# A change to a kernel

A Trainium2 kernel in raw Bass. Each change is traced through the code before it is run; then its result is given, and at the end why.

## The inputs

From the reference program:

~~~python
D_MODEL = 1024
BATCH = 1
SEQ = 256
DEPTH = 1
D_MIX = D_MODEL
MLA_HEADS = 8
MLA_NOPE = 64
MLA_ROPE = 32
MLA_V = 64
MLA_Q_RANK = 384
MLA_KV_RANK = 256
ROPE_BASE = 10000.0
MOBA_HEADS = 8
MOBA_HEAD_DIM = 64
MOBA_BLOCK = 256
MOBA_TOPK = 3
Q_BLOCK = 128
D_FF = 2816
FFN_RES = 0.5
EPS = 1e-6
NEG_INF = -1e30
IN_SPLITS = (MLA_Q_RANK, MLA_KV_RANK, MLA_ROPE,
             MOBA_HEADS * MOBA_HEAD_DIM, MOBA_HEADS * MOBA_HEAD_DIM, MOBA_HEADS * MOBA_HEAD_DIM)
D_IN = sum(IN_SPLITS)
D_CAT = MLA_HEADS * MLA_V + MOBA_HEADS * MOBA_HEAD_DIM
DEPTH_2 = 2
CHUNK = 64
N_MIXERS = 4
NORM_EPS = 1e-6
PLE_DIM = 256
SSD_D_INNER = 2 * D_MODEL
SSD_HEAD_DIM = 64
SSD_HEADS = SSD_D_INNER // SSD_HEAD_DIM
SSD_GROUPS = 4
SSD_HEADS_PER_GROUP = SSD_HEADS // SSD_GROUPS
SSD_STATE = 128
SSD_CONV = 4
SSD_CONV_DIM = SSD_D_INNER + 2 * SSD_GROUPS * SSD_STATE
SSD_IN_DIM = SSD_D_INNER + SSD_CONV_DIM + SSD_HEADS
RET_HEADS = 4
RET_QK_DIM = D_MODEL // RET_HEADS
DIFF_HEADS = 8
def setup_inputs(seed=0):
    out = dict(first_inputs(seed))
    for name, value in second_inputs(seed + 1).items():
        if name != "x":
            out[name + "_2"] = value
    return out
def setup_inputs(seed=0):
    import zlib
    import numpy as np
    out = dict(_drawn_inputs(seed))
    spreads = {}
    factors = {'ffn1_norm': 4.05,
     'mix_norm': 4.4,
     'mla_q_norm': 8.0,
     'mla_kv_norm': 8.0,
     'ffn2_norm': 5.013,
     'ffn_norm_2': 5.385,
     'ple_norm_2': 5.606,
     'ret_norm_2': 3.23}
    for name, (base, spread) in spreads.items():
        noise = np.random.default_rng([zlib.crc32(name.encode()), seed]).standard_normal(out[name].shape)
        drawn = base * np.exp(spread * noise) if base else spread * noise
        out[name] = __import__('jax').numpy.asarray(drawn.astype(out[name].dtype))
    for name, factor in factors.items():
        out[name] = (out[name] * factor).astype(out[name].dtype)
    return out
~~~

## The kernel

This version passes the check below. Parts that the changes do not touch are left out, as marked.

~~~python
from contextlib import ExitStack
import numpy as np
import concourse.bass as bass
from concourse import mybir
ALU = mybir.AluOpType
ACT = mybir.ActivationFunctionType
AX_X = mybir.AxisListType.X
F32 = mybir.dt.float32
F32R = mybir.dt.float32r
I32 = mybir.dt.int32
U32 = mybir.dt.uint32
P = 128
S = 256
NT = S // P
D = 1024
KD = D // P
# ... lines 17 to 19 left out
BANK = 512
FF = 2816
PAIRS = FF // (2 * P)
# ... lines 23 to 25 left out
AHEAD = 2
Q_RANK, KV_RANK, ROPE, HALF = 384, 256, 32, 16
NOPE, VD, HD, HEADS = 64, 64, 64, 8
QK = NOPE + ROPE
# ... lines 30 to 34 left out
SSD_HEADS, SSD_GROUPS, SSD_P = 32, 4, 64
HEADS_OF_GROUP = SSD_HEADS // SSD_GROUPS
SSD_RING = 4
TURN_BANKS = ((0, 1, 6, 7, 2, 3, 4, 5), (4, 5, 6, 7, 0, 1, 2, 3))
CONV_DIM = DI + 2 * SSD_GROUPS * P
CONV_PAIRS = CONV_DIM // (2 * P)
X_PAIRS = DI // (2 * P)
GROUP = DI // SSD_GROUPS
# ... lines 43 to 54 left out
PEER_HEADS, KEYS, TOPK = 8, 128, 16
# ... lines 56 to 62 left out
C_MASKT = C_MASK + TRI
C_INV = C_MASKT + TRI
C_IOTA = C_INV + HALF
C_END = C_IOTA + TOPK
R_DECAY = 0
R_COS = R_DECAY + RET_HEADS * TRI
R_SIN = R_COS + S
R_END = R_SIN + S
V_QN, V_KVN, V_DTB, V_ALOG, V_SKIP, V_END = 0, 384, 640, 672, 704, 736
# ... lines 72 to 77 stand in the diff
U_MIX = 3 + 4 + 2 + 2 + 1 + 4
U_SSD = 1 + CONV_PAIRS + 8 + 8
U_PEER = 1 + 8
U_PLE = 4 + 1
U_RET = 8 + 8 + 8 + 8
A_FFN1 = 0
A_MIX = A_FFN1 + U_FFN
A_FFN2 = A_MIX + U_MIX
A_SSD = A_FFN2 + U_FFN
A_PEER0 = A_SSD + U_SSD
A_PLE0 = A_PEER0 + U_PEER
A_RET = A_PLE0 + U_PLE
A_PEER1 = A_RET + U_RET
A_PLE1 = A_PEER1 + U_PEER
UNITS = A_PLE1 + U_PLE
WHOLE = (A_PEER0, A_PEER1)
SPLIT_UNITS = [u for u in range(UNITS) if u not in WHOLE]
SPLIT_NO = {u: i for i, u in enumerate(SPLIT_UNITS)}
def shape_constants():
    c = np.zeros((P, C_END), np.float32)
# ... lines 98 to 122 left out
def build(nc, x, pos_row, pos_col, consts_d, ret_consts_d, vecs_d, gains_d, gain_cols_d, wide_d, units_d, conv_d, pt_d, uv0, uv1, out):
    with ExitStack() as ctx:
        def sb(name, shape, dt=F32):
            return ctx.enter_context(nc.sbuf_tensor(name, shape, dt))
        def sem(name):
            return ctx.enter_context(nc.semaphore(name))
# ... lines 129 to 132 left out
        bank = [ctx.enter_context(nc.psum_tensor(f"bank{i}", [P, BANK], F32)) for i in range(8)]
        h = sb("h", [P, NT, D])
        xn = sb("xn", [P, NT, D])
        xT = (sb("xT_hi", [P, KD, S], F32R),
# ... lines 137 to 143 left out
        consts = sb("consts", [P, C_END])
# ... lines 145 to 160 left out
        zeros = consts[:, C_MASKT + P:C_MASKT + 2 * P]
# ... lines 162 to 194 left out
        at_k = at[0]
# ... lines 196 to 266 left out
        ple_gate = region(at, "ple_gate", NT, D)
        ple_mul = region(at, "ple_mul", NT, D)
# ... lines 269 to 295 left out
        lw_used = sem("lw_used")
# ... lines 297 to 301 left out
        act_order = sem("act_order")
        h_ready = sem("h_ready")
        squared = sem("squared")
        mean_ready = sem("mean_ready")
# ... lines 306 to 311 stand in the diff
        h_product = sem("h_product")
        hT_high = sem("hT_high")
        hT_ready = sem("hT_ready")
        ang_ready = sem("ang_ready")
# ... lines 316 to 356 left out
        conv_done = sem("conv_done")
# ... lines 358 to 367 left out
        e_ready = sem("e_ready")
# ... lines 369 to 400 left out
        pg_ready = sem("pg_ready")
# ... lines 402 to 404 left out
        def wait_h(eng, n, t):
            if n == N_FFN1:
                eng.wait_ge(x_loaded[t], 16)
            elif n == N_SSD:
                eng.wait_ge(normed, 2 * N_FINAL1 + t + 1)
            else:
                eng.wait_ge(h_ready, 2 * (H_OF[n] - 1) + t + 1)
# ... lines 412 to 414 left out
        def _(sp):
# ... lines 416 to 422 left out
            with sp.Fori(0, turns_of_ring - 1) as i:
                for e in range(RING):
                    sp.wait_ge(lw_used, RING * i + (e + 1))
                    load_unit(RING * i + (RING + e), e)
            for u in range(turns_of_ring * RING, UNITS):
                sp.wait_ge(lw_used, u - RING + 1)
                load_unit(u, u % RING)
            for t in range(NT):
                sp.wait_ge(normed, 2 * N_FINAL + t + 1)
# ... lines 432 to 434 left out
        def _(pool):
            def gathers(layer):
                table = (uv0, uv1)[layer]
                done = layer * ROWS * TOPK
                with pool.Fori(0, ROWS // 2) as i:
                    for par in range(2):
                        pool.wait_ge(expert_ready, i * 2 + (layer * (ROWS + 1) + par + 1))
                        for k in range(TOPK):
                            slot = k % SLOTS
                            pool.wait_ge(slot_free, i * (2 * TOPK) + (done + SLOTS * layer + par * TOPK + k + 1))
                            pool.sem_inc(gather_turn, 1)
                            nc.gpsimd.indirect_dma_start(
# ... lines 447 to 452 stand in the diff
            for t in range(NT):
                nc.gpsimd.tensor_tensor(
                    y[:, t, :].rearrange("p (h c) -> p h c", c=SSD_P), xs[:, t, :].rearrange("p (h c) -> p h c", c=SSD_P),
                    vecs[:, V_SKIP:V_SKIP + SSD_HEADS].unsqueeze(2).to_broadcast([P, SSD_HEADS, SSD_P]),
# ... lines 457 to 461 left out
        def peer_rows(eng, tile, rows):
            first = tile * PEER_HEADS
            if tile == 0:
                rows(first, 0, LATE_HEADS)
                first += 2
            with eng.Fori(0, ((tile + 1) * PEER_HEADS - first) // 2) as i:
                rows(first, i, {})
        def ffn_bodies(eng, body):
            peeled = (PAIRS - 1) % 4
# ... lines 471 to 476 left out
        def _(act):
            n_act = [0]
            def link(ins):
                n_act[0] += 1
                ins.then_inc(act_order, 1)
                act.wait_ge(act_order, n_act[0])
# ... lines 483 to 485 left out
            def high_part(u, i=0):
                no = SPLIT_NO[u]
                act.wait_ge(lw_loaded[u % RING], i * (12 // RING * 16) + 16 * (u // RING + 1))
                if no >= HIGHS:
                    act.wait_ge(lw_used, i * 12 + (SPLIT_UNITS[no - HIGHS] + 1))
                copy(w_hi[:, no % HIGHS, :], lw[:, u % RING, :]).then_inc(hi_ready, 1)
            def split(last):
                for u in range(units_split[0], min(last, UNITS)):
                    if u not in WHOLE:
                        high_part(u)
                units_split[0] = max(units_split[0], min(last, UNITS))
            def multiplied(n, ahead=AHEAD):
                split(n + ahead)
                act.wait_ge(lw_used, n)
# ... lines 500 to 503 left out
            def norm(n, ahead=0):
                if n != N_FFN1:
                    square_root_table(n)
                for t in range(NT):
                    wait_h(act, n, t)
                    nc.scalar.activation(xn[:, t, :], h[:, t, :], ACT.Square, accum_out=ss[:, t:t + 1]).then_inc(squared, 1)
                    act.wait_ge(mean_ready, NT * n + t + 1)
                    nc.scalar.activation(rt[:, t:t + 1], ms[:, t:t + 1], ACT.Sqrt).then_inc(root_ready, 1)
                split(ahead)
                if n == N_FFN1:
                    act.wait_ge(gain_col_loaded, 16)
                    act.wait_ge(consts_loaded, 16)
                if n in T_OF:
                    for b in range(4):
                        act.wait_ge(turned, 4 * T_OF[n] + b + 1)
                        for e in range(2):
                            k = 2 * b + e
                            ins = nc.scalar.activation(xT[0][:, k, :], bank[TURN_BANK[n] + b][:, e * S:(e + 1) * S], ACT.Identity,
                                                       scale=gain_col[:, T_OF[n], k:k + 1])
                        ins.then_inc(xT_act, 1)
            def ffn(f):
                first = (A_FFN1, A_FFN2)[f]
                def silu(j, i=0):
                    act.wait_ge(lw_used, i * 12 + (first + (3 * j + 1 if j else 2)))
                    for ft in range(2):
                        nc.scalar.activation(sg[:, j % 2, ft, :], bank[2 * (j % 2) + ft][:, 0:S], ACT.Silu).then_inc(silu_done, 1)
# ... lines 530 to 542 left out
            def angles():
                act.wait_ge(ang_ready, 1)
                nc.scalar.activation(sin[:, :, :], ang[:, :, :], ACT.Sin)
                nc.scalar.activation(cos[:, :, :], ang[:, :, :], ACT.Sin, scale=0.5).then_inc(sin_ready, 1)
            def attention():
# ... lines 548 to 575 left out
                for t in range(NT):
                    for c in range(2):
                        src = bank[(0, 1, 3, 4)[2 * t + c]][:, :].rearrange("p (h c) -> p h c", c=NOPE + VD)
                        copy(kf[:, t, 4 * c:4 * c + 4, 0:NOPE], src[:, :, 0:NOPE]).then_inc(kv_act, 1)
                        copy(vv[:, t, 4 * c:4 * c + 4, :], src[:, :, NOPE:]).then_inc(kv_act, 1)
# ... lines 581 to 604 left out
                for b in range(4):
                    act.wait_ge(catT_done, b + 1)
                    copy(xT[0][:, 2 * b:2 * b + 2, :], bank[b][:, :].rearrange("p (k s) -> p k s", s=S)).then_inc(catT_act, 1)
# ... lines 608 to 611 left out
            def group_turn(m):
                dst = (yT, roT)[m]
                for i in range(8):
                    act.wait_ge(yT_done, 8 * m + i + 1)
                    copy(dst[0][:, 2 * i:2 * i + 2, :], bank[TURN_BANKS[m][i]][:, :].rearrange("p (k s) -> p k s", s=S)).then_inc(yT_act, 1)
# ... lines 617 to 619 left out
            def ssd():
# ... lines 621 to 623 left out
                copy(dt_turned[0:SSD_HEADS, :], bank[6][0:SSD_HEADS, 0:S]).then_inc(dt_moved, 1)
                act.wait_ge(dt_abs, 1)
                nc.scalar.activation(dts[:, 2], dts[:, 1], ACT.Exp, scale=-1.0).then_inc(dt_exp, 1)
                act.wait_ge(dt_one, 1)
                nc.scalar.activation(dts[:, 4], dts[:, 3], ACT.Ln).then_inc(dt_log, 1)
                def first_tap(i):
# ... lines 630 to 634 left out
                    for e in range(2):
                        c = 2 * i + e
                        nc.scalar.activation(conv_acc[:, i % 2, e, :], bank[i % 4][:, e * S:(e + 1) * S], ACT.Identity,
                                             bias=conv[:, c, 4:5], scale=conv[:, c, 3:4]).then_inc(conv_first, 1)
                def conv_silu(i):
                    act.wait_ge(conv_done, i + 1)
# ... lines 641 to 660 left out
                def decay_of(i):
# ... lines 662 to 668 left out
                    ins.then_inc(e_ready, 1)
                def gate(c):
                    act.wait_ge(lw_used, A_SSD + 1 + CONV_PAIRS + 2 * (c + 1))
                    for t in range(NT):
                        copy(z[:, t, c * BANK:(c + 1) * BANK], bank[6 + t][:, :]).then_inc(z_ready, 1)
                def silu(c):
                    act.wait_ge(z_ready, NT * (c + 1))
                    for t in range(NT):
                        part = z[:, t, c * BANK:(c + 1) * BANK]
                        nc.scalar.activation(part, part, ACT.Silu).then_inc(z_gated, 1)
# ... lines 679 to 705 left out
            def retention():
                for c in range(4):
                    multiplied(A_RET + 8 + 2 * (c + 1))
                    copy(rv[:, 0, c * BANK:(c + 1) * BANK], bank[4 + 2 * (c % 2)][:, :]).then_inc(rv_act, 1)
# ... lines 710 to 715 left out
                def silu(i):
                    for t in range(NT):
                        nc.scalar.activation(rgate[:, t, i * BANK:(i + 1) * BANK], bank[2 * (i % 2) + t][:, :], ACT.Silu).then_inc(rg_ready, 1)
# ... lines 719 to 729 left out
                act.wait_ge(lw_used, A_RET + 24)
                silu(RET_HEADS - 1)
                group_turn(1)
            def peer_keys(layer):
                first = (A_PEER0, A_PEER1)[layer]
                act.wait_ge(lw_loaded[first % RING], 16 * (first // RING + 1))
                act.wait_ge(lw_used, first)
                copy(wide[:, :], lw[:, first % RING, :]).then_inc(lw_used, 1)
                act.dma_start(pt_whole, pt_d[:, layer]).then_inc(pt_loaded, 16)
            def peer(layer):
                first = (A_PEER0, A_PEER1)[layer]
# ... lines 741 to 745 left out
                def scores(i):
                    act.wait_ge(score_done, 8 * layer + i + 1)
                    src = bank[6 + i % 2][:, :].rearrange("p (t k) -> p t k", t=NT)
                    for t in ((slice(0, NT),) if i < 7 else (slice(0, 1), slice(1, 2))):
                        dst = score[:, 0:ROWS, :].rearrange("p (t r) k -> p t r k", t=NT)[:, t, i, :]
                        copy(dst, src[:, t, :]).then_inc(score_act, 1)
# ... lines 752 to 761 left out
                def two_rows(row, i, late):
                    for par in range(2):
                        for k in range(TOPK):
                            if (par, k) in late:
                                split(first + 1 + late[par, k] + 1)
# ... lines 767 to 776 left out
                for tile in range(NT):
                    peer_rows(act, tile, two_rows)
                    if tile == 0:
                        split((A_PLE0, A_PLE1)[layer] + HIGHS)
                        act.wait_ge(pt_loaded, 16 * (layer + 1))
                        copy(pT[0], pt_whole).then_inc(pT_high, 1)
            def ple(layer):
                if layer == 0:
# ... lines 785 to 803 stand in the diff
            norm(N_FFN2)
            ffn(1)
            norm(N_FINAL1)
            norm(N_SSD)
            load_gain(N_PEER1)
            ssd()
            norm(N_PEER0)
# ... lines 811 to 813 left out
            norm(N_PLE0)
            ple(0)
            norm(N_RET)
            retention()
            norm(N_PEER1)
            peer_keys(1)
            peer(1)
            norm(N_PLE1)
            ple(1)
            norm(N_FINAL)
        @block.vector
        def _(dve):
            n_dve = [0]
            V = nc.vector
            def link(ins):
                n_dve[0] += 1
                ins.then_inc(dve_order, 1)
                dve.wait_ge(dve_order, n_dve[0])
# ... lines 832 to 837 left out
            def split(last):
                for u in range(units_split[0], min(last, UNITS)):
                    if u not in WHOLE:
                        low_part(u)
                units_split[0] = max(units_split[0], min(last, UNITS))
            def multiplied(n):
                split(n + AHEAD)
                dve.wait_ge(lw_used, n)
# ... lines 846 to 848 left out
            def norm(n, ahead=0):
                for t in range(NT):
                    dve.wait_ge(squared, NT * n + t + 1)
                    V.tensor_scalar(ms[:, t:t + 1], ss[:, t:t + 1], 1.0 / D, EPS, ALU.mult, ALU.add).then_inc(mean_ready, 1)
                    dve.wait_ge(root_ready, NT * n + t + 1)
                    link(V.reciprocal(rs[:, t:t + 1], rt[:, t:t + 1]))
                    if n in T_OF:
                        V.tensor_scalar(xn[:, t, :], h[:, t, :], rs[:, t:t + 1], None, ALU.mult).then_inc(normed, 1)
                    else:
                        dst = h if n == N_FINAL1 else xn
                        if t == 0:
                            wait_gain(dve, n)
                        V.scalar_tensor_tensor(dst[:, t, :], h[:, t, :], rs[:, t:t + 1], gain[:, ROW_OF[n] % 2, :],
                                               ALU.mult, ALU.mult).then_inc(normed, 1)
                split(ahead)
                if n in T_OF:
                    if n == N_FFN1:
                        dve.wait_ge(gain_col_loaded, 16)
                    for b in range(4):
                        dve.wait_ge(xT_act, 4 * T_OF[n] + b + 1)
                        for e in range(2):
                            k = 2 * b + e
                            ins = V.scalar_tensor_tensor(xT[1][:, k, :], bank[TURN_BANK[n] + b][:, e * S:(e + 1) * S], gain_col[:, T_OF[n], k:k + 1],
                                                         xT[0][:, k, :].bitcast(F32), ALU.mult, ALU.subtract)
                        ins.then_inc(xT_dve, 1)
            def row_gain(n):
# ... lines 875 to 877 left out
                link(ins)
            def add_to_h(sources, scale=None, last=True):
                for i, (b, t, c) in enumerate(sources):
                    part = h[:, t, c:c + BANK]
                    if scale is None:
                        ins = V.tensor_tensor(part, bank[b][:, :], part, ALU.add)
                    else:
# ... lines 885 to 890 stand in the diff
                    pairs = PAIRS * f + j
                    for ft in range(2):
                        dve.wait_ge(silu_done, i * 8 + (2 * pairs + ft + 1))
                        if ft == 0 and pairs:
                            dve.wait_ge(hT_ready, i * 4 + pairs)
                        V.tensor_tensor(h_full[:, ft, :], sg[:, j % 2, ft, :], bank[2 * (j % 2) + ft][:, S:2 * S],
# ... lines 897 to 901 left out
                def body(j, i):
                    u = first + 3 * j + 2
# ... lines 904 to 907 left out
                split(first + 4)
                hidden(0)
                split(first + 5)
                if f == 0:
# ... lines 912 to 919 stand in the diff
                V.tensor_scalar(pos_hi_i[:, :], pos_i[:, :], 16, None, ALU.arith_shift_right)
                link(V.tensor_copy(posf[:, :], pos_i[:, S:]))
                V.tensor_copy(pos_hi[:, :], pos_hi_i[:, :])
                link(V.tensor_scalar(pos_i[:, :], pos_i[:, :], 0xffff, None, ALU.bitwise_and))
                link(V.tensor_copy(pos_lo[:, :], pos_i[:, :]))
                spans = ((0, 0, P), (1, P, S))
                for t, a, n in spans:
                    link(V.tensor_scalar(far[:, a:a + n], pos_hi[:, 0:n], pos_hi[:, S + t:S + t + 1], 65536.0, ALU.subtract, ALU.mult))
                    link(V.scalar_tensor_tensor(dist[:, a:a + n], pos_lo[:, 0:n], pos_lo[:, S + t:S + t + 1], far[:, a:a + n],
                                                ALU.subtract, ALU.add))
                link(V.scalar_tensor_tensor(dist[:, :], dist[:, :], -1.0, dist[:, :], ALU.mult, ALU.max))
                for t in range(NT):
                    link(V.tensor_scalar(ang[:, t, :], inv_freq, posf[:, t:t + 1], None, ALU.mult))
                link(V.tensor_scalar(turns[:, :, :], ang[:, :, :], float(1 / (2 * np.pi)), 12582912.0, ALU.mult, ALU.add))
                link(V.tensor_scalar(turns[:, :, :], turns[:, :, :], -12582912.0, None, ALU.add))
                parts = (6.25, 0.03125, 31.0 / 16384.0)
                for part in parts + (float(2 * np.pi - sum(parts)),):
                    link(V.scalar_tensor_tensor(ang[:, :, :], turns[:, :, :], -part, ang[:, :, :], ALU.mult, ALU.add))
# ... lines 938 to 955 left out
            def attention():
# ... lines 957 to 973 left out
                for i, n in enumerate((2, 2, 1)):
                    dve.wait_ge(cT_act, i + 1)
                    low_of(cT, slice(2 * i, 2 * i + n), bank[2 + i][:, 0:n * S]).then_inc(cT_dve, 1)
# ... lines 977 to 998 left out
                for g in range(2 * HEADS):
# ... lines 1000 to 1003 left out
                    if g >= HEADS:
                        bias = nbias[:, g % SOFT_RING, :]
                        link(V.scalar_tensor_tensor(bias, dist[:, :], -(2.0 ** -(g - HEADS + 1)), mask, ALU.mult, ALU.add))
# ... lines 1007 to 1009 left out
                    scale = float(np.float32(QK ** -0.5)) if g < HEADS else HD ** -0.5
                    slot = g % SOFT_RING
                    V.scalar_tensor_tensor(sbias[:, slot, :], bank[g % 2][:, 0:TRI], scale, bias, ALU.mult, ALU.add).then_inc(s_read, 1)
# ... lines 1013 to 1016 left out
                        normalise(0)
                normalise(1)
                for b in range(4):
# ... lines 1020 to 1028 stand in the diff
            def group_norm(m, g, src, gate):
                dve.wait_ge(grp_root, 4 * m + g + 1)
                link(V.reciprocal(grs[:, :, g:g + 1], grt[:, :, g:g + 1]))
                if g == 0:
                    dve.wait_ge(wide_loaded, 16 * (m + 1))
                for t in range(NT):
                    part = src[:, t, g * GROUP:(g + 1) * GROUP]
                    ins = V.scalar_tensor_tensor(part, part, grs[:, t, g:g + 1], wide[:, g * GROUP:(g + 1) * GROUP], ALU.mult, ALU.mult)
                    if gate is not None:
                        link(ins)
                        ins = V.tensor_tensor(part, part, gate[:, t, g * GROUP:(g + 1) * GROUP], ALU.mult)
                    ins.then_inc(grp_ready, 1)
            def group_out(m, src, gate=None):
                dst = (yT, roT)[m]
                def low(g):
                    for i in (2 * g, 2 * g + 1):
                        dve.wait_ge(yT_act, 8 * m + i + 1)
                        low_of(dst, slice(2 * i, 2 * i + 2), bank[TURN_BANKS[m][i]][:, :]).then_inc(yT_dve, 1)
                for g in range(4):
                    if gate is not None:
                        dve.wait_ge(rg_ready, NT * (g + 1))
                    group_norm(m, g, src, gate)
                    if g == 0 and m == 0:
                        group_mean(0, SSD_GROUPS - 1)
                    if g >= 1:
                        low(g - 1)
# ... lines 1055 to 1063 stand in the diff
                dve.wait_ge(dt_back, 1)
                dve.wait_ge(vecs_loaded, 16)
                for t in range(NT):
                    link(V.tensor_tensor(raw[:, t, :], bank[7][:, t * SSD_HEADS:(t + 1) * SSD_HEADS], vecs[:, V_DTB:V_DTB + SSD_HEADS], ALU.add))
# ... lines 1068 to 1071 left out
                link(V.scalar_tensor_tensor(rest, one, -1.0, e, ALU.add, ALU.subtract))
                link(V.reciprocal(inv, one))
                link(V.tensor_tensor(rest, rest, inv, ALU.mult))
                dve.wait_ge(dt_log, 1)
                link(V.tensor_tensor(rest, log, rest, ALU.subtract))
                link(V.scalar_tensor_tensor(dt, raw, 0.0, rest, ALU.max, ALU.add))
                V.scalar_tensor_tensor(a, dt, -1.0, ssd_a[:, :].unsqueeze(1).to_broadcast([P, NT, SSD_HEADS]), ALU.mult, ALU.mult).then_inc(a_ready, 1)
                def cums():
                    dve.wait_ge(cum_done, 1)
                    V.tensor_scalar(ncum, bank[7][:, 0:NT * SSD_HEADS].rearrange("p (t h) -> p t h", t=NT), -1.0, None, ALU.mult)
                    V.tensor_copy(suffix[:, :], bank[7][:, 64:96])
                    hi, lo = (a[0:SSD_HEADS] for a in cumT)
# ... lines 1084 to 1092 left out
                for i in range(CONV_PAIRS):
# ... lines 1094 to 1103 left out
                    ins.then_inc(conv_done, 1)
# ... lines 1105 to 1107 left out
                for t in range(NT):
                    V.tensor_tensor(xdt[:, t, :].rearrange("p (h c) -> p h c", c=SSD_P), xs[:, t, :].rearrange("p (h c) -> p h c", c=SSD_P),
                                    dt[:, t, :].unsqueeze(2).to_broadcast([P, SSD_HEADS, SSD_P]), ALU.mult).then_inc(xdt_ready, 1)
                split(A_SSD + 1 + CONV_PAIRS + AHEAD)
                def gate_y(g, tiles=range(NT)):
# ... lines 1113 to 1116 left out
                    for t in tiles:
                        part = y[:, t, g * GROUP:(g + 1) * GROUP]
                        link(V.tensor_tensor(part, bank[2 + 2 * (g % 2) + t][:, :], part, ALU.add))
                        V.tensor_tensor(part, part, z[:, t, g * GROUP:(g + 1) * GROUP], ALU.mult).then_inc(y_gated, 1)
                for i in range(SSD_HEADS):
                    if i == 0:
                        dve.wait_ge(cb_ready, SSD_GROUPS)
                    dve.wait_ge(e_ready, i + 1)
# ... lines 1125 to 1137 left out
            def retention():
                dve.wait_ge(ret_loaded, 16)
                for i in range(8):
                    multiplied(A_RET + i + 1)
                    src = bank[i % 4][:, :].rearrange("p (e s) -> p e s", s=S)
# ... lines 1143 to 1148 left out
                for c in range(4):
                    multiplied(A_RET + 8 + 2 * (c + 1))
                    V.tensor_copy(rv[:, 1, c * BANK:(c + 1) * BANK], bank[5 + 2 * (c % 2)][:, :]).then_inc(rv_dve, 1)
# ... lines 1152 to 1169 left out
            def peer(layer):
# ... lines 1171 to 1242 left out
                def two_rows(first, i, late):
                    tile = first // PEER_HEADS
                    for par in range(2):
# ... lines 1246 to 1250 left out
                        for k in range(TOPK):
# ... lines 1252 to 1265 left out
                            if (par, k) in late:
                                split(first_unit + 1 + late[par, k] + 1)
                        spread(i * (2 * TOPK) + (row * TOPK + TOPK - 1), par, TOPK - 1)
                for tile in range(NT):
                    peer_rows(dve, tile, two_rows)
                    if tile == 0:
                        split((A_PLE0, A_PLE1)[layer] + HIGHS)
                        dve.wait_ge(pT_high, layer + 1)
                        V.tensor_tensor(pT[1], pt_whole, pT[0].bitcast(F32), ALU.subtract).then_inc(pT_low, 1)
                    dve.wait_ge(slot_free, (layer + 1) * SLOTS + (layer * NT + tile + 1) * PEER_HEADS * TOPK)
                    add_to_h([(2 * tile + c, tile, c * BANK) for c in range(2)])
            def ple(layer):
# ... lines 1278 to 1293 stand in the diff
            norm(N_FFN2)
            ffn(1)
            norm(N_FINAL1)
            norm(N_SSD)
            ssd()
            norm(N_PEER0)
            peer(0)
            norm(N_PLE0)
            ple(0)
            norm(N_RET)
            retention()
            norm(N_PEER1)
            peer(1)
            norm(N_PLE1)
            ple(1)
            norm(N_FINAL)
        @block.tensor
        def _(pe):
            unit = [0]
            def mm(o, lhsT, rhs, start, stop, **more):
                return nc.tensor.matmul(o, lhsT, rhs, start=start, stop=stop, **more)
# ... lines 1315 to 1324 left out
            def product(o, lhsT, rhs, start, stop, **more):
                mm(o, lhsT[0], rhs[0], start, False, **more)
                mm(o, lhsT[0], rhs[1], False, False, **more)
                return mm(o, lhsT[1], rhs[0], False, stop, **more)
            def arrived(k):
                if arriving[0] and k % 2 == 0:
# ... lines 1331 to 1337 stand in the diff
                        for k in range(2):
                            ins = nc.tensor.transpose(bank[TURN_BANK[n] + b][:, k * S + t * P:k * S + (t + 1) * P],
                                                      xn[:, t, (2 * b + k) * P:(2 * b + k + 1) * P], ident)
                        if t == 1:
                            ins.then_inc(turned, 1)
                arriving[0] = (xT_dve, 4 * T_OF[n])
            ALL = slice(None)
            def turned_pair(outs, src, u=None, i=0, units_left=None):
                w = [a.rearrange("p (k n) -> p k n", k=KD) for a in next_unit(u, i)]
                for e in range(2):
                    if e == 1 and units_left is not None:
                        pe.wait_ge(lw_used, units_left)
                    for k in range(KD):
                        if e == 0:
                            arrived(k)
                        ins = product(outs[e], both(w, ALL, k, slice(e * P, (e + 1) * P)), both(src, ALL, k, ALL), k == 0, k == KD - 1)
                arriving[0] = None
                ins.then_inc(lw_used, 1)
            def halves(b):
                return b[:, 0:S], b[:, S:2 * S]
# ... lines 1358 to 1367 stand in the diff
                            ins = product(o, both(src, ALL, at_k + k, slice(t * P, (t + 1) * P)), both(w, ALL, k, slice(a, b)),
                                          at_k + k == 0, at_k + k == K - 1)
                        if k == n - 1:
                            ins.then_inc(lw_used, 1)
                        yield
                    at_k += n
                arriving[0] = None
            def ffn(f):
                first = (A_FFN1, A_FFN2)[f]
                def gate_up(u, j, i=0):
                    for g in range(2):
                        w = [a.rearrange("p (k n) -> p k n", k=KD) for a in next_unit(u + g, i)]
                        for ft in range(2):
                            for k in range(KD):
                                if ft == 0:
                                    arrived(k)
                                ins = product(bank[2 * (j % 2) + ft][:, g * S:(g + 1) * S], both(w, ALL, k, slice(ft * P, (ft + 1) * P)),
                                              both(xT, ALL, k, ALL), k == 0, k == KD - 1)
                        arriving[0] = None
                        ins.then_inc(lw_used, 1)
# ... lines 1388 to 1398 stand in the diff
                    gate_up(u, j, i)
                    down(u + 2, j - 1, i)
                gate_up(first, 0)
                ffn_bodies(pe, body)
                down(first + U_FFN - 1, PAIRS - 1)
                unit[0] = first + U_FFN
            def attention():
                half = LATENT // 2
                rows([(bank[2 * t + c][:, 0:half], t, c * half, (c + 1) * half) for t in range(NT) for c in range(2)],
                     xT, (3, 3, 2), LATENT)
                for i in range(4):
                    turned_pair(halves(bank[4 + i]), xT)
                pe.wait_ge(latent_act, 1)
                pe.wait_ge(latent_dve, 1)
                rows([(bank[t][:, :], t, 0, BANK) for t in range(NT)], xT, (4, 4), BANK)
# ... lines 1414 to 1445 left out
                def scores(g):
# ... lines 1447 to 1450 left out
                    mm(bank[g % 2][:, P:TRI], qh[:, P:S], kh[:, :], True, True).then_inc(s_done, 1)
# ... lines 1452 to 1458 left out
                def values(g):
# ... lines 1460 to 1463 left out
                    mm(o[0], probT[:, g % SOFT_RING, 0:P], v[0], True, True)
                    mm(o[1], probT[:, g % SOFT_RING, P:2 * P], v[0], True, False)
                    mm(o[1], probT[:, g % SOFT_RING, 2 * P:], v[1], False, True).then_inc(pv_done, 1)
# ... lines 1467 to 1473 left out
                for b in range(4):
                    if b % 2 == 0:
                        pe.wait_ge(attn_ready, b + 2)
                    for k in range(2):
                        for t in range(NT):
                            ins = nc.tensor.transpose(bank[b][:, k * S + t * P:k * S + (t + 1) * P], attn[:, t, (2 * b + k) * P:(2 * b + k + 1) * P], ident)
# ... lines 1480 to 1486 stand in the diff
                    if m == 1:
                        pe.wait_ge(ro_ready, NT * RET_HEADS)
                        pe.wait_ge(rg_ready, NT * (g + 1))
                    for i in (2 * g, 2 * g + 1):
                        for k in range(2):
# ... lines 1492 to 1503 stand in the diff
                                next(steps)
                            turn(g)
                    for _ in steps:
                        pass
            def ssd():
                def steps():
                    w = [a[:, 0:KD * SSD_HEADS].rearrange("p (k n) -> p k n", k=KD) for a in next_unit()]
                    for k in range(KD):
                        ins = product(bank[6][0:SSD_HEADS, 0:S], both(w, ALL, k, ALL), both(xT, ALL, k, ALL), k == 0, k == KD - 1)
                    ins.then_inc(lw_used, 1)
                    pe.wait_ge(dt_moved, 1)
                    for t in range(NT):
                        ins = nc.tensor.transpose(bank[7][:, t * SSD_HEADS:(t + 1) * SSD_HEADS], dt_turned[0:SSD_HEADS, t * P:(t + 1) * P],
                                                  ident[0:SSD_HEADS, 0:SSD_HEADS])
                    ins.then_inc(dt_back, 1)
                def cums():
# ... lines 1520 to 1524 left out
                    for t in range(NT):
                        ins = mm(bank[7][0:SSD_HEADS, (t + 1) * P:(t + 2) * P], a[:, t, :], tri, True, True)
# ... lines 1527 to 1536 left out
                for i in range(CONV_PAIRS):
                    if i >= 4:
                        pe.wait_ge(conv_done, i - 3)
                    turned_pair(halves(bank[i % 4]), xT)
                    if i == 0:
                        steps()
                    if i == 4:
# ... lines 1544 to 1550 stand in the diff
                            pe.wait_ge(z_ready, NT * c)
                        yield from row_steps([(bank[6 + t][:, :], t, 0, BANK) for t in range(NT)], xT, (4, 4), BANK)
                gate_steps = gates()
                pe.wait_ge(cum_ready, 1)
                for _ in range(Z_EARLY):
                    next(gate_steps)
                pe.wait_ge(conv_act, CONV_PAIRS)
                pe.wait_ge(xs_ready, X_PAIRS)
                pe.wait_ge(cum_ready, 1)
                for g in range(SSD_GROUPS):
                    B, C = bc[:, g, :], bc[:, SSD_GROUPS + g, :]
                    mm(bank[2 + g][:, 0:S], B[:, 0:P], C, True, True)
                    mm(bank[2 + g][:, S:TRI], B[:, P:S], C[:, P:S], True, True).then_inc(cb_done, 1)
                pe.wait_ge(cb_ready, SSD_GROUPS)
                pe.wait_ge(xdt_ready, NT)
                def segments(i):
                    if i >= 2:
                        pe.wait_ge(e_ready, i - 1)
# ... lines 1569 to 1594 left out
            def retention():
# ... lines 1596 to 1615 left out
                def outputs(i):
# ... lines 1617 to 1623 left out
                    mm(o[1], rsd[:, i % 2, S:], v[1], False, True).then_inc(ro_done, 1)
                for i in range(RET_HEADS):
# ... lines 1626 to 1628 left out
                    steps = row_steps([(bank[2 * (i % 2) + t][:, :], t, 0, BANK) for t in range(NT)], xT, (4, 4), BANK)
# ... lines 1630 to 1640 left out
            def peer(layer):
# ... lines 1642 to 1653 left out
                def two_rows(row, i, late):
                    tile = row // PEER_HEADS
                    for par in range(2):
                        for k in range(TOPK):
                            if (par, k) in late:
                                turned_pair(halves(bank[4 + late[par, k] % 2]), xT)
                            pe.wait_ge(diag_ready, i * (2 * TOPK) + ((layer * ROWS + row + par) * TOPK + k + 1))
                            for c in range(2):
                                ins = mm(bank[2 * tile + c][:, :], diag[:, k % DIAGS, :], rows_uv[:, k % SLOTS, D + c * BANK:D + (c + 1) * BANK],
# ... lines 1663 to 1668 left out
                for tile in range(NT):
                    peer_rows(pe, tile, two_rows)
                    if tile == 0:
                        pe.wait_ge(score_act, 9 * (layer + 1))
                        pe.wait_ge(pT_low, layer + 1)
                        rows([(bank[4 + 2 * c + t][:, :], t, c * BANK, (c + 1) * BANK) for c in range(2) for t in range(NT)], pT, (2,), D)
# ... lines 1675 to 1681 stand in the diff
            norm(N_MIX)
            attention()
            norm(N_FFN2)
            ffn(1)
            norm(N_SSD)
            ssd()
            peer_start(N_PEER0)
            norm(N_PEER0)
            peer(0)
            norm(N_PLE0)
            ple(N_PLE0)
            norm(N_RET)
            retention()
            peer_start(N_PEER1)
            norm(N_PEER1)
            peer(1)
            norm(N_PLE1)
            ple(N_PLE1)
def blocks(w, first, last, step, kts):
    k_tiles = np.asarray(w).reshape(-1, P, w.shape[-1])
    for a in range(first, last, step):
        k = 0
        for n in kts:
            part = k_tiles[k:k + n, :, a:a + step].transpose(1, 0, 2).reshape(P, -1)
# ... lines 1706 to 1776 left out
~~~

## The check

Each version is built for the chip and then run in the instruction-level simulator with its race detector on. The run must end, and the outputs must be finite and agree with the reference within bounds. A version can fail by a data race, a semaphore race, a deadlock, NaN or inf, wrong values, a read of memory that it has not written, or a refusal by the build. The simulator fills memory that was never written with NaN and refuses most reads of bytes that still belong to an earlier tile.

## Change 1, to the kernel above

~~~diff
--- before.py
+++ after.py
@@ -72,6 +72,8 @@
 (N_FFN1, N_MIX, N_FFN2, N_FINAL1, N_SSD, N_PEER0, N_PLE0, N_RET, N_PEER1, N_PLE1, N_FINAL) = range(11)
 T_OF = {n: i for i, n in enumerate((N_FFN1, N_MIX, N_FFN2, N_SSD, N_PEER0, N_PLE0, N_RET, N_PEER1, N_PLE1))}
 ROW_OF = {n: i for i, n in enumerate((N_FINAL1, N_PEER0, N_PEER1, N_FINAL))}
+(E_FFN1, E_MIX, E_FFN2, E_SSD, E_PLE0, E_RET, E_PLE1) = range(7)
+BUSY_BEFORE = {N_FFN1: 0, N_MIX: 6, N_FFN2: 6, N_SSD: 16, N_PEER0: 0, N_PLE0: 4, N_RET: 10, N_PEER1: 0, N_PLE1: 4}
 TURN_BANK = {n: 0 if n in (N_PLE0, N_PLE1) else 4 for n in T_OF}
 H_OF = {N_MIX: 1, N_FFN2: 2, N_FINAL1: 3, N_PEER0: 4, N_PLE0: 5, N_RET: 6, N_PEER1: 7, N_PLE1: 8, N_FINAL: 9}
 U_FFN = 3 * PAIRS
@@ -306,6 +308,7 @@
         root_ready = sem("root_ready")
         normed = sem("normed")
         turned = sem("turned")
+        first_tile = sem("first_tile")
         xT_act = sem("xT_act")
         xT_dve = sem("xT_dve")
         silu_done = sem("silu_done")
@@ -447,6 +450,7 @@
                                 out=rows_uv[:, slot, :], out_offset=None, in_=table,
                                 in_offset=bass.IndirectOffsetOnAxis(ap=expert[par][:, k:k + 1], axis=0),
                             ).then_inc(row_landed[slot], 16)
+            pool.wait_ge(normed, NT)
             nc.gpsimd.dma_start(wide[:, :], wide_d[0].partition_broadcast(P)).then_inc(wide_loaded, 16)
             pool.wait_ge(vecs_loaded, 16)
             pool.wait_ge(xs_ready, X_PAIRS)
@@ -785,19 +789,24 @@
                     act.wait_ge(slot_free, ROWS * TOPK + SLOTS)
                     act.dma_start(ret_consts[:, :], ret_consts_d).then_inc(ret_loaded, 16)
                 for c in range(2):
-                    multiplied((A_PLE0, A_PLE1)[layer] + 1 + 2 * (c + 1))
+                    n = (A_PLE0, A_PLE1)[layer] + 1 + 2 * (c + 1)
+                    split(n + AHEAD)
                     for t in range(NT):
+                        if c == 1 and t == 0:
+                            act.wait_ge(first_tile, (E_PLE0, E_PLE1)[layer] + 1)
+                        else:
+                            act.wait_ge(lw_used, n)
                         nc.scalar.activation(ple_gate[:, t, c * BANK:(c + 1) * BANK], bank[2 * c + t][:, :], ACT.Sigmoid).then_inc(pg_ready, 1)
                 split((A_PLE0, A_PLE1)[layer] + U_PLE + AHEAD)
             act.dma_start(consts[:, :], consts_d).then_inc(consts_loaded, 16)
             act.dma_start(gain_col[:, :, :], gain_cols_d).then_inc(gain_col_loaded, 16)
+            norm(N_FFN1, A_FFN1 + 1)
             act.dma_start(pos_i[:, 0:S], pos_row.partition_broadcast(P)).then_inc(pos_loaded, 16)
             act.dma_start(pos_i[:, S:], pos_col).then_inc(pos_loaded, 16)
             act.dma_start(vecs[:, :], vecs_d.partition_broadcast(P)).then_inc(vecs_loaded, 16)
             act.dma_start(conv[:, :, :], conv_d).then_inc(conv_loaded, 16)
             load_gain(N_FINAL1)
             load_gain(N_PEER0)
-            norm(N_FFN1, A_FFN1 + AHEAD)
             ffn(0)
             norm(N_MIX)
             attention()
@@ -885,6 +894,12 @@
                         ins = V.scalar_tensor_tensor(part, bank[b][:, :], scale, part, ALU.mult, ALU.add)
                     if last and (i + 1 == len(sources) or sources[i + 1][1] != t):
                         ins.then_inc(h_ready, 1)
+            def add_last(end, n, sources, scale=None):
+                split(n + 1)
+                dve.wait_ge(first_tile, end + 1)
+                add_to_h([x for x in sources if x[1] == 0], scale)
+                multiplied(n)
+                add_to_h([x for x in sources if x[1] == 1], scale)
             def ffn(f):
                 first = (A_FFN1, A_FFN2)[f]
                 def hidden(j, i=0):
@@ -912,8 +927,7 @@
                     positions()
                 ffn_bodies(dve, body)
                 units_split[0] = first + U_FFN + 2
-                multiplied(first + U_FFN)
-                add_to_h([(4 + 2 * t + c, t, c * BANK) for t in range(NT) for c in range(2)], 0.5)
+                add_last((E_FFN1, E_FFN2)[f], first + U_FFN, [(4 + 2 * t + c, t, c * BANK) for t in range(NT) for c in range(2)], 0.5)
             def positions():
                 dve.wait_ge(pos_loaded, 32)
                 dve.wait_ge(consts_loaded, 16)
@@ -1020,9 +1034,9 @@
                     dve.wait_ge(catT_act, b + 1)
                     low_of(xT, slice(2 * b, 2 * b + 2), bank[b][:, :]).then_inc(catT_dve, 1)
                 split(A_MIX + 15)
-                for c in range(2):
-                    multiplied(A_FFN2 - 2 * (1 - c))
-                    add_to_h([(4 + 2 * c + t, t, c * BANK) for t in range(NT)], last=c == 1)
+                multiplied(A_FFN2 - 2)
+                add_to_h([(4 + t, t, 0) for t in range(NT)], last=False)
+                add_last(E_MIX, A_FFN2, [(6 + t, t, BANK) for t in range(NT)])
             def group_mean(m, g):
                 dve.wait_ge(grp_squared, 8 * m + 2 * (g + 1))
                 V.tensor_scalar(gms[:, :, g:g + 1], gss[:, :, g:g + 1], 1.0 / GROUP, EPS, ALU.mult, ALU.add).then_inc(grp_mean, 1)
@@ -1055,9 +1069,9 @@
                     if g == 2:
                         split((A_PEER0, A_PEER1)[m] - 8 + HIGHS)
                 low(3)
-                for c in range(2):
-                    multiplied((A_PEER0, A_PEER1)[m] - 4 * (1 - c))
-                    add_to_h([(TURN_BANKS[m][2 * c + t], t, c * BANK) for t in range(NT)], last=c == 1)
+                multiplied((A_PEER0, A_PEER1)[m] - 4)
+                add_to_h([(TURN_BANKS[m][t], t, 0) for t in range(NT)], last=False)
+                add_last((E_SSD, E_RET)[m], (A_PEER0, A_PEER1)[m], [(TURN_BANKS[m][2 + t], t, BANK) for t in range(NT)])
             def ssd():
                 raw, mag, e, one, log, rest, inv, dt, ncum, a = (dts[:, i] for i in range(10))
                 split(A_SSD + 2 + AHEAD)
@@ -1278,16 +1292,14 @@
                 first = (A_PLE0, A_PLE1)[layer]
                 for c in range(2):
                     split(first + U_PLE + c * AHEAD)
-                    dve.wait_ge(pg_ready, 4 * layer + 2 * (c + 1))
                     part = slice(c * BANK, (c + 1) * BANK)
                     for t in range(NT):
-                        ins = V.tensor_tensor(ple_mul[:, t, part], bank[4 + 2 * c + t][:, :], ple_gate[:, t, part], ALU.mult)
-                    link(ins)
-                    for t in range(NT):
+                        dve.wait_ge(pg_ready, 4 * layer + 2 * c + t + 1)
+                        link(V.tensor_tensor(ple_mul[:, t, part], bank[4 + 2 * c + t][:, :], ple_gate[:, t, part], ALU.mult))
                         ins = V.tensor_tensor(h[:, t, part], h[:, t, part], ple_mul[:, t, part], ALU.add)
                         if c == 1:
                             ins.then_inc(h_ready, 1)
-            norm(N_FFN1, A_FFN1 + AHEAD)
+            norm(N_FFN1, A_FFN1 + 1)
             ffn(0)
             norm(N_MIX)
             attention()
@@ -1331,7 +1343,15 @@
                     pe.wait_ge(arriving[0][0], arriving[0][1] + k // 2 + 1)
             def both(parts, *at):
                 return [a[at] for a in parts]
+            def stay_busy(b, products):
+                for _ in range(products):
+                    mm(bank[b][:, 0:S], zeros, consts[:, 0:S], True, True)
             def norm(n):
+                if n in (N_PLE0, N_PLE1):
+                    wait_h(pe, n, 0)
+                if n == N_RET:
+                    pe.wait_ge(pg_ready, 4)
+                stay_busy(2 if n in (N_PEER0, N_PEER1) else 0, BUSY_BEFORE[n])
                 for t in range(NT):
                     pe.wait_ge(normed, 2 * n + t + 1)
                     for b in range(4):
@@ -1358,10 +1378,20 @@
             def rows(*layer):
                 for _ in row_steps(*layer):
                     pass
-            def row_steps(outs, src, kts, width):
+            def row_steps(outs, src, kts, width, by_tile=False):
                 K, at_k = sum(kts), 0
                 for n in kts:
                     w = [a[:, 0:n * width].rearrange("p (k n) -> p k n", n=width) for a in next_unit()]
+                    if by_tile and at_k + n == K:
+                        for o, t, a, b in outs:
+                            for k in range(n):
+                                if t == 0:
+                                    arrived(at_k + k)
+                                ins = product(o, both(src, ALL, at_k + k, slice(t * P, (t + 1) * P)), both(w, ALL, k, slice(a, b)),
+                                              at_k + k == 0, at_k + k == K - 1)
+                            ins.then_inc((first_tile, lw_used)[t], 1)
+                        yield
+                        break
                     for k in range(n):
                         arrived(at_k + k)
                         for o, t, a, b in outs:
@@ -1388,11 +1418,13 @@
                 def down(u, j, i=0):
                     w = [a.rearrange("p (e n) -> p e n", e=2) for a in next_unit(u, i)]
                     pe.wait_ge(hT_ready, i * 4 + (PAIRS * f + j + 1))
-                    for ft in range(2):
-                        for t in range(NT):
+                    for t, ft in ([(t, ft) for ft in range(2) for t in range(NT)] if j < PAIRS - 1 else
+                                  [(t, ft) for t in range(NT) for ft in range(2)]):
                             for c in range(2):
                                 ins = product(bank[4 + 2 * t + c][:, :], both(hT, ALL, j % 2, ft, slice(t * P, (t + 1) * P)),
                                               both(w, ALL, ft, slice(c * BANK, (c + 1) * BANK)), j == 0 and ft == 0, True, skip_group_check=True)
+                            if j == PAIRS - 1 and (t, ft) == (0, 1):
+                                ins.then_inc(first_tile, 1)
                     ins.then_inc(lw_used, 1)
                 def body(j, i):
                     u = first + 3 * j - 1
@@ -1480,7 +1512,7 @@
                     ins.then_inc(catT_done, 1)
                 arriving[0] = (catT_dve, 0)
                 for c in range(2):
-                    rows([(bank[4 + 2 * c + t][:, :], t, 0, BANK) for t in range(NT)], xT, (4, 4), BANK)
+                    rows([(bank[4 + 2 * c + t][:, :], t, 0, BANK) for t in range(NT)], xT, (4, 4), BANK, c == 1)
             def group_out(m, src, srcT):
                 def turn(g):
                     pe.wait_ge(grp_ready, 8 * m + 2 * (g + 1))
@@ -1492,12 +1524,15 @@
                             for t in range(NT):
                                 ins = nc.tensor.transpose(bank[TURN_BANKS[m][i]][:, k * S + t * P:k * S + (t + 1) * P], src[:, t, (2 * i + k) * P:(2 * i + k + 1) * P], ident)
                         ins.then_inc(yT_done, 1)
+                if m == 0:
+                    pe.wait_ge(e_ready, SSD_HEADS)
+                    stay_busy(0, 8)
                 turn(0)
                 turn(1)
                 pe.wait_ge(yT_dve, 8 * m + 2)
                 arriving[0] = (yT_dve, 8 * m)
                 for c in range(2):
-                    steps = row_steps([(bank[TURN_BANKS[m][2 * c + t]][:, :], t, 0, BANK) for t in range(NT)], srcT, (4, 4, 4, 4), BANK)
+                    steps = row_steps([(bank[TURN_BANKS[m][2 * c + t]][:, :], t, 0, BANK) for t in range(NT)], srcT, (4, 4, 4, 4), BANK, c == 1)
                     if c == 0:
                         for g in (2, 3):
                             for _ in range(4):
@@ -1544,7 +1579,6 @@
                         cums()
                     if 2 <= i < X_PAIRS + 2:
                         xs_turn(i - 2)
-                pe.wait_ge(conv_done, CONV_PAIRS)
                 def gates():
                     for c in range(SSD_GROUPS):
                         if c >= 1:
@@ -1675,7 +1709,7 @@
             def ple(n):
                 pe.wait_ge(xT_dve, 4 * T_OF[n] + 2)
                 for c in range(2):
-                    rows([(bank[2 * c + t][:, :], t, 0, BANK) for t in range(NT)], xT, (4, 4), BANK)
+                    rows([(bank[2 * c + t][:, :], t, 0, BANK) for t in range(NT)], xT, (4, 4), BANK, c == 1)
             pe.wait_ge(consts_loaded, 16)
             norm(N_FFN1)
             ffn(0)
~~~

### Trace

1. Hunks in diff order.
 - Constants: `E_*` = 0..6 and `BUSY_BEFORE`.
 - New semaphore `first_tile`.
 - Pool: `wait_ge(normed, NT)` before the `wide` DMA.
 - ACT `ple`: `multiplied` becomes `split` plus a wait per tile, on `first_tile` for c=1, t=0.
 - ACT start: `norm(N_FFN1, A_FFN1 + 1)` precedes the pos, vecs, conv and gain loads.
 - DVE: new `add_last`, used after ffn, attention and `group_out`.
 - DVE `ple`: per-tile `pg_ready` waits. DVE `norm(N_FFN1, A_FFN1 + 1)`.
 - PE: `stay_busy`, with waits before it in `norm`.
 - PE `row_steps(by_tile)`, and the `down` order for the last pair.
 - PE `rows(..., c == 1)` in attention, `group_out` and `ple`.
 - PE `group_out`: waits for `e_ready`, then 8 products into bank 0.
 - PE `ssd`: drops `wait_ge(conv_done, CONV_PAIRS)`.

2. `first_tile` counts. PE executes ffn(0), attention, ffn(1), ssd, ple(0), retention, ple(1). Increments:
 - `down` with j = 10 gives one at `(t, ft) == (0, 1)`.
 - Each `by_tile` call has two outs, t=0 and t=1, and `(first_tile, lw_used)[t]` gives one each.
 The totals are 1..7 in that order, and the waits are `end + 1` with E_FFN1=0, E_MIX=1, E_FFN2=2, E_SSD=3, E_PLE0=4, E_RET=5, E_PLE1=6. They match. Only PE increments it, so no foreign increment can satisfy a wait.

3. Does `lw_used` still get one increment per unit? In the last block of `by_tile`, tile 1's last product increments it, and `break` skips the ordinary loop. `arriving[0] = None` still runs after the loop. The start flag `at_k + k == 0` is false because at_k is 4 or 12. The two outs are separate banks, so regrouping by tile changes no accumulation. It yields once rather than four times, but `group_out` counts `next(steps)` only for c == 0, whose flag is False. Closed.

4. `down` inside the hardware loop: (PAIRS-1) % 4 = 10 % 4 = 2, so bodies 1 and 2 are peeled and the loop holds j = 3..6, passing j-1 = 2..5. All are below 10, so the reordered branch occurs only in `down(first + U_FFN - 1, PAIRS - 1)`. There the order is (0,0),(0,1),(1,0),(1,1). Banks 4 and 5 finish before the increment on the (0,1), c=1 product. Matmuls complete in program order according to the Trainium skill's TensorE page, so bank 4 is finished too. DVE then reads 4 and 5 while PE writes 6 and 7, so no bank is shared.

5. The other early reads:
 - attention: DVE reads bank 6 while PE writes 7.
 - ssd: `TURN_BANKS[0][2], [3]` = 6, 7. retention: `TURN_BANKS[1][2], [3]` = 6, 7.
 - ple: ACT reads bank 2 while PE writes 3.
 All are different banks, as the PSUM page's rule on collisions requires.

6. `h_ready` counts. Each filtered `add_to_h` call ends with one increment, so `add_last` gives two. The c=0 parts use `last=False`. Totals: 2, 4, 6, 8 after ssd, 10 after peer(0), 12 after ple(0), 14 after retention, 16 after peer(1). The PE wait for N_PLE0 is 2*(5-1)+0+1 = 9, for N_PLE1 2*(8-1)+1 = 15. Both are the tile 0 addition of the matching peer.

7. Can `split(n + 1)` in `add_last` deadlock before `first_tile`? The old code ran `split(n + AHEAD)`, up to unit n+1, before waiting for `lw_used` n. The new call asks for one unit less, then the same `split(n+2)` in `multiplied`. Unit n-1, which PE needs before `first_tile`, is prepared too, by this call or an earlier one; that preparation precedes the wait. After retention and ssd, unit n is in `WHOLE` and skipped. In ffn `units_split` is already first + U_FFN + 2, so the split is empty. `low_part` is left out, but its demands on `lw_used` cannot be stronger than those the old call met before tile 1 ended, except for the last increment. If preparing unit n waited for `lw_used` n, the old unit n+1 would have waited for n+1 under a fixed ring and hung. Closed.

8. What starts earlier after `h_ready` for tile 0? ACT writes `xn[:, 0, :]` and `ss` by Square while PE multiplies tile 1. PE then reads `hT`, `xT`, `yT` or `roT` and the weight buffers. `xn` has its own `sb`; the declarations of `hT`, `yT` and `roT` are left out, so an alias cannot be excluded, but none is printed. DVE itself only reaches its norm after tile 1's addition, so `ms`, `rs` and the `xn` result are not early. In ple, ACT waits for `lw_used` n at t=1 before its norm, so nothing is early there.

9. `stay_busy(0, ...)` writes bank 0. Who last reads it?
 - N_MIX, N_SSD: pair 10 uses banks 0 and 1. `silu_done` leads to DVE's `h_full`, then `hT_ready`, for which PE waits in `down(…, 10)`.
 - N_FFN2: `catT_act` and `catT_dve` precede; `arriving[0] = (catT_dve, 0)` makes PE wait for all four.
 - N_PLE: bank 0 is read by the tile 0 addition, ordered by `wait_h` 9 or 15 through DVE's order and bank 1's later read.
 - N_RET: sigmoids read banks 0..3 and `pg_ready` 4 follows all four.
 - `group_out(0)`: `segments` waits for `e_ready` i-1 from i=2, a two-bank ring; `e_ready` 32 covers every reader.
 - N_FFN1 and both PEER norms have zero products.
 No accumulation is open in bank 0 at these places. Later users overwrite with start=True or transposes.

10. Operands of `stay_busy`: fp32 `zeros` [128,128] and `consts[:, 0:S]`, out [128,256] in one bank. Stationary and moving operands are both fp32 SBUF, 128 partitions. PE waits for `consts_loaded` before the first norm. The result is never read.

11. Removed `conv_done` wait. What did it protect? Banks 2 and 3 hold conv pairs 10 and 11; their next printed writer is the `cb` product on `bank[2 + g]`. Before it stands `wait_ge(conv_act, CONV_PAIRS)`, and `conv_silu(i)` begins with `act.wait_ge(conv_done, i + 1)`, which carries the order. The early gate steps write banks 6 and 7: bank 6 was emptied before `dt_moved`, bank 7's reads stand before `cum_ready`, still waited for. `xs_turn`'s banks are left out; `xs_ready` remains before the later writes to banks 4 and 5. Removing this wait cannot hang: `conv_done` is only incremented and waited for with `wait_ge`.

12. DVE ple: `pg_ready` ≥ 4*layer + 2c + t + 1 matches ACT's order of c, then t. The read of `bank[4 + 2c + t]` is of projections finished in the peer phase, an earlier PE unit than either ACT wait. `link` separates the product from the addition. The tile 0 `h_ready` follows both of its column halves on DVE.

13. Startup. ACT's norm waits for `x_loaded`, `gain_col_loaded`, `consts_loaded` and DVE signals, none from the delayed loads. `positions` waits for `pos_loaded` 32 inside ffn(0), and ACT issues the loads before ffn. Pool's `normed` ≥ 2 is met by N_FFN1 alone.
 Does the shorter split starve unit 1? PE needs units 0 and 1 before `silu(0)`, which waits for `lw_used` first+2. DVE runs `split(first + 4)` before `hidden(0)`. ACT's counterpart is in lines left out. If it had no split before `silu(0)`, PE and ACT would hang. This is open; no printed line shows the fault.

14. Weighing. Counts, banks and orders close on printed lines. The riskiest new access is DVE reading a tile 0 bank before the unit ends, closed by `(first_tile, lw_used)[t]` and separate banks. Residual risks are ACT's unprinted opening of ffn (a hang) and an unprinted alias of `xn` (a race). The forecast is a pass.

Verdict before the run: it passes the check (chance of passing: 83 in 100).

### Result

The version passed the check.

## Why change 1 passed

A near version deadlocked:

~~~text
DeadlockException: Deadlock detected!
simulate(): machine quiescent with 63 timeline(s) still parked — deadlock:
  core 0 I-1007: parked on SemWait { wait: SyncWait { sync_type: semaphore, id: 122, ant_name: Some("h_ready"), wait_mode: sem_ge_imm, wait_value: Some(3), wait_reg: None }, receive_overhead_ns: 8 }
  core 0 I-122: parked on SemWait { wait: SyncWait { sync_type: semaphore, id: 180, ant_name: Some("xs_ready"), wait_mode: sem_ge_imm, wait_value: Some(8), wait_reg: None }, receive_overhead_ns: 35 }
[cut]
~~~

From that version to this one:

~~~diff
--- before.py
+++ after.py
@@ -1383,4 +1383,14 @@
                 for n in kts:
                     w = [a[:, 0:n * width].rearrange("p (k n) -> p k n", n=width) for a in next_unit()]
+                    if by_tile and at_k + n == K:
+                        for o, t, a, b in outs:
+                            for k in range(n):
+                                if t == 0:
+                                    arrived(at_k + k)
+                                ins = product(o, both(src, ALL, at_k + k, slice(t * P, (t + 1) * P)), both(w, ALL, k, slice(a, b)),
+                                              at_k + k == 0, at_k + k == K - 1)
+                            ins.then_inc((first_tile, lw_used)[t], 1)
+                        yield
+                        break
                     for k in range(n):
                         arrived(at_k + k)
~~~

The place most easily broken is the DVE wait on the new counter, `dve.wait_ge(first_tile, end + 1)` in `add_last`. The final projections of attention, `group_out` and `ple` all depend on one line to feed it: `ins.then_inc((first_tile, lw_used)[t], 1)` in `row_steps`. It runs once with t = 0 and once with t = 1, so each of those phases adds one to `first_tile` and still one to `lw_used` for its last unit. With the increment in `down`, the counts are 1 to 7, matching E_FFN1 to E_PLE1.

The near version lacks exactly that branch. ffn(0) raises `first_tile` to 1. `add_last(E_MIX, ...)` then needs 2, and the next increment would be in ffn(1), which PE cannot reach because its N_FFN2 norm needs `normed`, produced by DVE. The message agrees: the wait for `h_ready` 3 is that of N_FFN2, tile 0, 2*(2-1)+0+1. The `xs_ready` 8 wait is Pool's `X_PAIRS` wait, a consequence. The printed part of the message shows neither the DVE nor the PE wait, so that link comes from the code. The deciding rule also comes from the code: a `wait_ge` needs enough increments that do not themselves depend on it.

The trace in hindsight. The forecast was right. Steps 2 and 3 decided it: they count one `first_tile` and one `lw_used` increment per split unit, which the near version's deadlock confirms as the point that matters. Step 13's list of what ACT's first norm waits for is incomplete: it also waits for `turned`, raised by PE, and through `split` for `lw_loaded`. Neither comes from the delayed loads. Step 13's doubt, whether ACT prepares unit 1 before `silu(0)`, is settled by the pass as far as hanging goes. Step 8's doubt about an alias of `xn` is answered, as far as a race goes, by the race detector's silence. Step 4's peeling, step 7's view of `low_part`, step 9's `e_ready` ring and step 11's link from `conv_done` through `conv_act` rest partly on left-out lines. The pass reports no race or hang there, but says nothing about a chip run.

To carry over. When a change adds a semaphore with numbered phases, count one increment for each phase in program order, and check that the producer can reach each increment without something that the waiting engine makes after its wait.
